# A change to a kernel

A Trainium2 kernel in Tile. Each change is traced through the code before it is run; then its result is given, and at the end why.

## The inputs

From the reference program:

~~~python
D_MODEL = 1024
BATCH = 1
SEQ = 512
DEPTH = 2
N_EVEN = (DEPTH + 1) // 2
N_ODD = DEPTH // 2
NORM_EPS = 1e-6
RG_WIDTH = D_MODEL
RG_HEADS = 8
RG_HEAD_DIM = RG_WIDTH // RG_HEADS
RG_CONV = 4
RG_C = 8.0
RG_CONV_LEFT = 2
SC_WIDTH = D_MODEL
SC_CONV = 3
SC_CONV_LEFT = 1
EVEN_IN = 2 * RG_WIDTH + 4 * SC_WIDTH
EVEN_MIX = RG_WIDTH + SC_WIDTH
GLA_HEADS = 4
GLA_KEY = D_MODEL // 2
GLA_VAL = D_MODEL
GLA_DK = GLA_KEY // GLA_HEADS
GLA_DV = GLA_VAL // GLA_HEADS
GLA_RANK = 16
GLA_NORMALIZER = 16.0
GLA_CHUNK = 64
ODD_IN = 2 * GLA_KEY + 2 * GLA_VAL + 2 * GLA_RANK
N_A_LAYERS = DEPTH // 2
N_B_LAYERS = DEPTH - N_A_LAYERS
HEAD_DIM = 64
SB_HEADS = D_MODEL // HEAD_DIM
NSA_HEADS = D_MODEL // HEAD_DIM
NSA_KV_HEADS = 4
NSA_GROUP = NSA_HEADS // NSA_KV_HEADS
N_BRANCHES = 3
ROPE_DIMS = HEAD_DIM // 4
ROPE_THETA = 500000.0
D_FF = -(-8 * D_MODEL // (3 * 256)) * 256
Q_BLOCK = 128
SEL_Q_BLOCK = 64
CMP_BLOCK = 32
CMP_STRIDE = 16
CMP_HIDDEN = 4 * HEAD_DIM
SEL_BLOCK = 64
def setup_inputs(seed=0):
    out = dict(first_inputs(seed))
    for name, value in second_inputs(seed + 1).items():
        if name != "x":
            out[name + "_2"] = value
    return out
def setup_inputs(seed=0):
    import zlib
    import numpy as np
    out = dict(_drawn_inputs(seed))
    spreads = {}
    factors = {'rg_gate_b': 8.0,
     'ffn1_norm_2': 8.0,
     'mix_norm_2': 6.218,
     'ffn2_norm_2': 8.0,
     'kv_norm_2': 8.0,
     'nsa_k_norm_2': 8.0,
     'cmp_pos_k_2': 8.0,
     'cmp_pos_v_2': 36.208,
     'nsa_q_norm_2': 8.0}
    for name, (base, spread) in spreads.items():
        noise = np.random.default_rng([zlib.crc32(name.encode()), seed]).standard_normal(out[name].shape)
        drawn = base * np.exp(spread * noise) if base else spread * noise
        out[name] = __import__('jax').numpy.asarray(drawn.astype(out[name].dtype))
    for name, factor in factors.items():
        out[name] = (out[name] * factor).astype(out[name].dtype)
    return out
~~~

## The kernel

This version passes the check below. Parts that the changes do not touch are left out, as marked.

~~~python
from contextlib import ExitStack
import numpy as np
import concourse.bass as bass
import concourse.tile as tile
from concourse import mybir
F32 = mybir.dt.float32
F32R = mybir.dt.float32r
AF = mybir.ActivationFunctionType
OP = mybir.AluOpType
AX = mybir.AxisListType
PSUM = bass.MemoryType.PSUM
T = 512
WS = 2
FULL = slice(None)
HALVES = [slice(0, 256), slice(256, 512)]
EPS = 1e-6
NEG = -1e30
_COLS = [
    ("even_pre", 8), ("even_post", 8), ("odd_pre", 8), ("odd_post", 8),
    ("ffn1_0", 8), ("ffn1_1", 8), ("mix_0", 8), ("mix_1", 8), ("ffn2_0", 8), ("ffn2_1", 8), ("kv", 8),
    ("conv_w", 32), ("conv_b", 8), ("sc_w", 24), ("gate_b", 32), ("lam", 16), ("b_gate", 8),
    ("pos_k", 16), ("pos_v", 16),
]
COL = {}
# ... lines 25 to 28 left out
NCOL = _n
_CC = [("ident", 128), ("one", 2), ("eps", 2), ("half", 2)]
_CG = [("low", 128), ("upp", 128), ("reset", 512)]
_CS = [("tri", 128), ("neg", 128), ("past", 128)]
_CN = [("causal", 512), ("cos", 32), ("sin", 32), ("ccos", 8), ("csin", 8), ("cmask", 128), ("anyv", 4), ("bmask", 4)]
def _offsets(cols):
    o, n = {}, 0
    for k, w in cols:
        o[k] = (n, w)
        n += w
    return o, n
class Table:
    def __init__(self, t, cols):
        self.t, (self.o, self.n) = t, _offsets(cols)
    def __getitem__(self, k):
        n, w = self.o[k]
        return self.t[:, n:n + w]
class Kernel:
    def __init__(self, tc, A, start=None, stop=None):
        self.tc, self.nc, self.A, self.start, self.stop = tc, tc.nc, A, start, stop
    def tmp(self, w=512, dt=F32, name="tmp"):
        return self.tp.tile([128, w], dt, tag="tmp" if dt == F32 else "tmpr", name=name)
    def wload(self, src, n=2048):
        nc = self.nc
        ws = self.sb.tile([128, n], F32, tag="ws", name="ws")
        wh = self.sb.tile([128, n], F32R, tag="wh", name="wh")
        wl = self.sb.tile([128, n], F32R, tag="wl", name="wl")
        with self.tc.high_priority():
            nc.sync.dma_start(ws, src)
            for a in range(0, n, 1024):
                b = min(a + 1024, n)
                nc.scalar.activation(wh[:, a:b], ws[:, a:b], AF.Copy)
                nc.vector.tensor_tensor(wl[:, a:b], ws[:, a:b], wh[:, a:b].bitcast(F32), OP.subtract)
        return wh, wl
    def mm3(self, ps, L, R, start, stop):
        mm = self.nc.tensor.matmul
        mm(ps, L[0], R[0], start=start, stop=False)
        mm(ps, L[0], R[1], start=False, stop=False)
        mm(ps, L[1], R[0], start=False, stop=stop)
    def hilo(self, src, hi, lo):
        self.nc.scalar.activation(hi, src, AF.Copy)
        self.nc.vector.tensor_tensor(lo, src, hi.bitcast(F32), OP.subtract)
    def proj(self, w, x, width=256, nk=8, ms=None):
        wh, wl = w
        ms = range(width // 128) if ms is None else ms
        out = [self.pj.tile([128, T], F32, tag="pj", name="pj") for _ in ms]
        for ps, m in zip(out, ms):
            for k in range(nk):
                s = slice(k * width + m * 128, k * width + m * 128 + 128)
                self.mm3(ps, (wh[:, s], wl[:, s]), (x[0][:, k, :], x[1][:, k, :]), k == 0, k == nk - 1)
        return out
    def proj_t(self, w, x, tt):
        wh, wl = w
        ps = self.pj.tile([128, 256], F32, tag="pj", name="pjt")
        s = slice(tt * 128, tt * 128 + 128)
        for k in range(8):
            c = slice(k * 256, k * 256 + 256)
            self.mm3(ps, (x[0][:, k, s], x[1][:, k, s]), (wh[:, c], wl[:, c]), k == 0, k == 7)
        return ps
    def sq_acc(self, N, src, m, s=FULL):
        nc = self.nc
        if m == 0:
            if s.start in (None, 0):
                N["acc"] = self.sb.tile([128, T], F32, tag="acc", name="acc")
            nc.scalar.activation(N["acc"][:, s], src, AF.Square)
        else:
            q = self.sb.tile([128, T], F32, tag="sq", name="sq")
            nc.scalar.activation(q[:, s], src, AF.Square)
            nc.gpsimd.tensor_tensor(N["acc"][:, s], N["acc"][:, s], q[:, s], OP.add)
    def rstd(self, N, s=FULL):
        nc = self.nc
        if s.start in (None, 0):
            N["R"] = self.sb.tile([128, T], F32, tag="R", name="R")
# ... lines 102 to 104 left out
        ps = self.pss.tile([128, T], F32, tag="ss", name="ss")[:, s]
# ... lines 106 to 111 left out
    def newton(self, ms, y, t, table=True):
        nc = self.nc
        if table:
            nc.scalar.activation(y, ms, AF.Abs_reciprocal_sqrt)
        else:
            nc.scalar.activation(y, ms, AF.Ln)
            nc.scalar.activation(y, y, AF.Exp, scale=-0.5)
        nc.vector.tensor_tensor(t, ms, y, OP.mult)
        nc.vector.tensor_tensor(t, t, y, OP.mult)
        nc.vector.tensor_scalar(t, t, -0.5, 1.5, op0=OP.mult, op1=OP.add)
    def r_tok(self, R):
        nc = self.nc
        ps = self.pss.tile([128, 4, 128], F32, tag="ss", name="rt")
        for j in range(4):
            nc.tensor.transpose(ps[:, j, :], R[:, 128 * j:128 * j + 128], self.ident)
        r = self.sb.tile([128, 4], F32, tag="rtok", name="rtok")
        nc.vector.tensor_copy(r, ps[:, :, 0])
        return r
    def xg_new(self):
        return (self.sb.tile([128, 8, T], F32R, tag="xh", name="xh"),
                self.sb.tile([128, 8, T], F32R, tag="xl", name="xl"))
    def xg(self, xg, m, g, s=FULL):
        nc = self.nc
        gc = self.prm[:, COL[g] + m:COL[g] + m + 1]
        nc.scalar.activation(xg[0][:, m, s], self.h[m][:, s], AF.Copy, scale=gc)
        nc.vector.scalar_tensor_tensor(xg[1][:, m, s], self.h[m][:, s], gc, xg[0][:, m, s].bitcast(F32),
                                       op0=OP.mult, op1=OP.subtract)
    def finish(self, m, g, s=FULL):
        if g is None:
            self.nc.sync.dma_start(self.A["out"][:, m, s], self.h[m][:, s])
            return
        if m == 0 and s.start in (None, 0):
            self.xn, self.N = self.xg_new(), {}
        self.xg(self.xn, m, g, s)
        self.sq_acc(self.N, self.h[m][:, s], m, s)
    def post(self, N, x, tag, g, nxt, s):
        nc = self.nc
        for m in range(8):
            gc = self.prm[:, COL[g] + m:COL[g] + m + 1]
            t = self.tp.tile([128, 256], F32, tag=tag, name="xs")
            nc.sync.dma_start(t, x[:, m, s])
            h = self.h[m][:, s]
            nc.vector.scalar_tensor_tensor(h, h, gc, N["R"][:, s], op0=OP.mult, op1=OP.mult)
            nc.gpsimd.tensor_tensor(h, t, h, OP.add)
            self.finish(m, nxt, s)
    def out_post(self, chunks, Y, x, tag, g, nxt):
        nc = self.nc
        W, N = [self.wload(c) for c in chunks], {}
        A, B = HALVES
        def out(m, s):
            wh, wl = W[m // 4]
            ps = self.pj.tile([128, T], F32, tag="pj", name="y")
            for k in range(4):
                c = slice(k * 512 + m % 4 * 128, k * 512 + m % 4 * 128 + 128)
                self.mm3(ps[:, s], (wh[:, c], wl[:, c]), [t[:, s] for t in Y[k]], k == 0, k == 3)
            nc.vector.tensor_tensor(self.h[m][:, s], ps[:, s], self.h[m][:, s], OP.add)
            self.sq_acc(N, self.h[m][:, s], m, s)
# ... lines 169 to 179 left out
    def out_part(self, m, w, Y, first):
        wh, wl = w
        ps = self.pj.tile([128, T], F32, tag="pj", name="y")
        for k in range(4):
            c = slice(k * 512 + m % 4 * 128, k * 512 + m % 4 * 128 + 128)
            self.mm3(ps, (wh[:, c], wl[:, c]), Y[k], k == 0, k == 3)
        if first:
            self.nc.scalar.activation(self.h[m], ps, AF.Copy)
        else:
            self.nc.vector.tensor_tensor(self.h[m], ps, self.h[m], OP.add)
    def begin(self, ws, x):
        out = [[self.pj.tile([128, T], F32, tag="pj", name="pj") for _ in range(2)] for _ in ws]
# ... lines 192 to 203 left out
    def run(self):
        tc, nc, A = self.tc, self.nc, self.A
        with ExitStack() as stack:
            sb0 = stack.enter_context(tc.tile_pool(name="sb", bufs=1))
            self.dr = stack.enter_context(tc.tile_pool(name="dr", bufs=1, space=bass.MemoryType.DRAM))
# ... lines 209 to 211 left out
            cc = sb0.tile([128, _offsets(_CC)[1]], F32, name="cc")
            self.h = [sb0.tile([128, T], F32, name=f"h{m}") for m in range(8)]
            self.prm = sb0.tile([128, NCOL], F32, name="prm")
# ... lines 215 to 222 left out
            self.ones = sb0.tile([128, 128], F32R, name="ones")
# ... lines 224 to 242 left out
    def even(self):
        tc, nc, A, prm = self.tc, self.nc, self.A, self.prm
        x, N = self.xn, self.N
        def col(k, j):
            return prm[:, COL[k] + j:COL[k] + j + 1]
        with tc.tile_pool(name="ev", bufs=1, reuse_waits="tile") as p0, tc.tile_pool(name="evp", bufs=1, space=PSUM, reuse_waits="tile") as pp:
# ... lines 249 to 251 left out
            def et():
                return p.tile([128, T], F32, tag="et", name="et")
            sm = p.tile([128, 8, 16], F32, tag="sm", name="sm")
# ... lines 255 to 271 left out
            hb = p0.tile([128, 32], F32, name="hb")
            nc.vector.tensor_scalar(hb, prm[:, COL["gate_b"]:COL["gate_b"] + 32], 0.5, None, op0=OP.mult)
            def scaled(ps, dst):
                nc.vector.tensor_tensor(dst, ps, N["R"], OP.mult)
            def conv(pad, n, w, m, bias, out):
                if bias is None:
                    nc.vector.tensor_scalar(out, pad[:, 0:T], col(w, m), None, op0=OP.mult)
                else:
                    nc.vector.tensor_scalar(out, pad[:, 0:T], col(w, m), bias, op0=OP.mult, op1=OP.add)
                for k in range(1, n):
                    nc.vector.scalar_tensor_tensor(out, pad[:, k:k + T], col(w, 8 * k + m), out,
                                                   op0=OP.mult, op1=OP.add)
            def padded(left, n):
                t = p.tile([128, 516], F32, tag="pad", name="pad")
                nc.gpsimd.memset(t[:, 0:left], 0.0)
                nc.gpsimd.memset(t[:, left + T:T + n - 1], 0.0)
                return t
            def gates(c, gw, ua, ur, sz, yh, yl):
                ths, as_, tis = [], [], []
                t2 = p.tile([128, 2, T], F32, tag="e2", name="t2")
                for d in range(2):
                    for i in range(2):
                        ps = self.pj.tile([128, T], F32, tag="g", name="g")
# ... lines 295 to 319 left out
            def silu2(ps):
                z = et()
                scaled(ps, z)
                sz = p.tile([128, T], F32, tag="sz", name="sz")
                nc.scalar.activation(sz, z, AF.Tanh, scale=0.5)
                nc.vector.scalar_tensor_tensor(sz, sz, 1.0, z, op0=OP.add, op1=OP.mult)
                return sz
            Y = gw = None
            for i in range(4):
# ... lines 329 to 331 left out
                Y = [(p.tile([128, T], F32R, tag="yh", name="yh"), p.tile([128, T], F32R, tag="yl", name="yl"))
# ... lines 333 to 336 left out
                for m in range(2):
# ... lines 338 to 340 left out
                    ua = p.tile([128, T], F32, tag="ua", name="ua")
                    c = 2 * i + m
                    conv(pad, 4, "conv_w", c, col("conv_b", c), ua)
                    ur = (p.tile([128, T], F32R, tag="uar", name="uh"), p.tile([128, T], F32R, tag="uar", name="ul"))
# ... lines 345 to 383 left out
            self.resid = self.dr.tile([128, 8, T], F32, name="resid")
            for m in range(8):
                nc.sync.dma_start(self.resid[:, m, :], self.h[m])
    def odd(self):
        tc, nc, A, prm = self.tc, self.nc, self.A, self.prm
        x, N = self.xn, self.N
        with tc.tile_pool(name="od", bufs=1, reuse_waits="tile") as p0, \
                tc.tile_pool(name="odp", bufs=1, space=PSUM, reuse_waits="tile") as pp:
# ... lines 392 to 394 left out
            cg = p0.tile([128, _offsets(_CG)[1]], F32, name="cg")
# ... lines 396 to 398 left out
            def blocks(t):
                return t.rearrange("p (b t) -> p b t", t=128)
            def low_rank():
                wh, wl = self.wload(A["od_lr"], 256)
                ps = ps_.tile([128, T], F32, tag="pj", name="lr")
# ... lines 404 to 408 left out
                lrs = p0.tile([128, T], F32R, name="lrs")
# ... lines 410 to 412 left out
                ws = self.sb.tile([128, 2, T], F32, tag="ws", name="wgs")
# ... lines 414 to 417 left out
                wt = self.sb.tile([128, 2, T], F32R, tag="wh", name="wgh")
                wg = p0.tile([128, 2, T], F32R, name="wg")
# ... lines 420 to 423 left out
            def decay(h, d):
                ps = ps_.tile([128, T], F32, tag="z", name="z")
# ... lines 426 to 436 left out
                sm = p.tile([128, 3, 4], F32, tag="sm", name="sm")
# ... lines 438 to 445 left out
            def scaled(q, k, e, u):
                nc.vector.tensor_tensor(e, q, e, OP.mult)
                nc.vector.tensor_tensor(u, k, u, OP.mult)
                Q, K = ([p.tile([128, T], F32R, tag="tmpr", name="gq") for _ in range(2)] for _ in range(2))
                self.hilo(u, *K)
                self.hilo(e, *Q)
                return Q, K
            def scores(d, u, Q, K):
                pt = ps_.tile([128, 4, 128], F32, tag="c", name="kt")
                for j in range(4):
                    nc.tensor.transpose(pt[:, j, :], u[:, 128 * j:128 * j + 128], self.ident)
                KT = [p.tile([128, 4, 128], F32R, tag="tmpr", name="gt") for _ in range(2)]
                self.hilo(pt, *KT)
                ps = ps_.tile([128, 4, 128], F32, tag="c", name="A")
# ... lines 460 to 466 left out
            def states(d, KT, V, sm):
                S, out = None, {}
                order = [0, 1, 2, 3] if d == 0 else [3, 2, 1, 0]
                for a, j in enumerate(order[:3]):
                    ps = ps_.tile([128, 256], F32, tag="c", name="U")
                    self.mm3(ps, (KT[0][:, j, :], KT[1][:, j, :]), V[j], True, True)
                    Sn = p.tile([128, 256], F32, tag="S", name="S")
# ... lines 474 to 478 left out
                    S = Sn
                    n = order[a + 1]
                    f = sm[:, 0, n:n + 1]
                    Sh, Sl = (p.tile([128, 256], F32R, tag="Sh", name="Sh") for _ in range(2))
# ... lines 483 to 486 left out
            def values(h):
                w, V = self.wload(A["od_v"][h]), []
                for j in range(4):
                    ps = self.proj_t(w, x, j)
                    f = rt[:, j:j + 1]
                    vh, vl = (p.tile([128, 256], F32R, tag=t, name=t) for t in ("vh", "vl"))
                    nc.scalar.activation(vh, ps, AF.Copy, scale=f)
                    nc.vector.scalar_tensor_tensor(vl, ps, f, vh.bitcast(F32), op0=OP.mult, op1=OP.subtract)
                    V.append((vh, vl))
                return V
            def gate(h):
                w = self.wload(A["od_r"][h])
                gr = p.tile([128, 4, 256], F32, tag="gr", name="gr")
                for j in range(4):
                    ps = self.proj_t(w, x, j)
                    nc.vector.tensor_scalar(gr[:, j, :], ps, rt[:, j:j + 1], None, op0=OP.mult)
                nc.scalar.activation(gr, gr, AF.Silu)
                tc.keep_in_program_order(nc.scalar.preload_act_table_set("natural_log_exp_and_others"))
                nc.gpsimd.tensor_tensor(gr, gr, og[:, None, :].to_broadcast([128, 4, 256]), OP.mult)
                return gr
            def outputs(AT, V, Qs, Ss):
                st = p.tile([128, 4, 4], F32, tag="sm", name="st")
                pos = []
                for j in range(4):
                    if j % 2 == 0:
                        po = ps_.tile([128, 2, 256], F32, tag="o", name="o")
# ... lines 513 to 518 left out
                    sq = p.tile([128, 256], F32, tag="o", name="sq")
# ... lines 520 to 526 left out
            def gated(pos, y, gr):
                pt = [ps_.tile([128, 4, 128], F32, tag="c", name="ot") for _ in range(2)]
                for j in range(4):
                    o = p.tile([128, 256], F32, tag="o", name="o")
# ... lines 531 to 533 left out
                O = []
                for e in range(2):
                    oh = p.tile([128, 4, 128], F32R, tag="oh", name="oh")
                    ol = p.tile([128, 4, 128], F32R, tag="ol", name="ol")
# ... lines 538 to 540 left out
            def queries(hp):
# ... lines 542 to 544 left out
                for m in range(2):
                    q = p.tile([128, T], F32, tag="qk", name="q")
                    nc.vector.scalar_tensor_tensor(q, pq[m], 128.0 ** -0.5, N["R"], op0=OP.mult, op1=OP.mult)
                    qk.append([q])
                for m in range(2):
                    pk = self.proj(wk, x, ms=[m])[0]
                    k = p.tile([128, T], F32, tag="qk", name="k")
# ... lines 552 to 557 left out
            E = [decay(0, d) for d in range(2)]
            V = values(0)
            O = []
            for h in range(4):
# ... lines 562 to 570 left out
                AT = [p.tile([128, T], F32R, tag="tmpr", name="at") for _ in range(2)]
# ... lines 572 to 576 left out
                if h < 3:
                    E = [decay(h + 1, d) for d in range(2)]
                pos, y = outputs(AT, V, Q, Ss)
                if h < 3:
                    V = values(h + 1)
                O += gated(pos, y, gr)
                if h == 1:
# ... lines 584 to 587 left out
                    O = []
            self.out_post([A["od_out"][1, n] for n in range(2)], O, self.resid, "S", "odd_post", "ffn1_0")
    def sb_mixer(self):
        tc, nc, A = self.tc, self.nc, self.A
        x, N = self.xn, self.N
        with tc.tile_pool(name="sa", bufs=1, reuse_waits="tile") as p0, \
                tc.tile_pool(name="sap", bufs=1, space=PSUM, reuse_waits="tile") as pp:
# ... lines 595 to 597 left out
            cs = p0.tile([128, 384], F32, name="cs")
            nc.sync.dma_start(cs, A["cs"])
            csr = p0.tile([128, 256], F32R, name="csr")
            nc.vector.tensor_copy(csr, cs[:, :256])
            tri, neg = csr[:, :128], csr[:, 128:]
            O = []
            banks = [[(0, 0, 512)], [(1, 0, 384), (3, 384, 128)], [(2, 0, 256)]]
            place = {kb: (i, c, w) for i, bank in enumerate(banks) for kb, c, w in bank}
            def logs(q, kh, kl):
                zs, Ls = [], []
                for bank in banks:
                    W = sum(w for _, _, w in bank)
                    z = ps_.tile([128, T], F32, tag="z", name="z")
# ... lines 611 to 616 left out
                    u, L = (p.tile([128, T], F32, tag="tmp", name="lt") for _ in range(2))
# ... lines 618 to 624 left out
                    lh, ll = (p.tile([128, T], F32R, tag="tmpr", name="lr") for _ in range(2))
# ... lines 626 to 629 left out
            def rest(hd, V, zs, Ls):
                ws = []
                for bank, z in zip(banks, zs):
                    W = sum(w for _, _, w in bank)
# ... lines 634 to 641 left out
                    u = p.tile([128, T], F32, tag="wt", name="wt")
                    nc.scalar.activation(u[:, :W], z[:, :W], AF.Exp)
                    wh, wl = (p.tile([128, T], F32R, tag="wr", name="wr") for _ in range(2))
                    self.hilo(u[:, :W], wh[:, :W], wl[:, :W])
                    ws.append((wh, wl))
                o = ps_.tile([64, T], F32, tag="o", name="o")
# ... lines 648 to 652 left out
                if hd % 2 == 0:
                    O.append((p.tile([128, T], F32R, tag="oh", name="oh"), p.tile([128, T], F32R, tag="ol", name="ol")))
# ... lines 655 to 657 left out
            def st():
                return p.tile([128, T], F32R, tag="st", name="st")
            def values(i):
                w, V = self.wload(A["sb_v"][i]), []
                for j in range(4):
                    ps = self.proj_t(w, x, j)
                    f = rt[:, j:j + 1]
                    vh, vl = (p.tile([128, 256], F32R, tag=t, name=t) for t in ("vh", "vl"))
                    nc.scalar.activation(vh, ps, AF.Copy, scale=f)
                    nc.vector.scalar_tensor_tensor(vl, ps, f, vh.bitcast(F32), op0=OP.mult, op1=OP.subtract)
                    V.append((vh, vl))
                return V
            def pair(pr):
                w = self.wload(A["sb_qk"][pr])
                if pr == 0:
                    pq, pk = self.begin([w], x)[0]
                    tc.keep_in_program_order(nc.scalar.preload_act_table_set("natural_log_exp_and_others"))
                else:
                    pq, pk = self.proj(w, x)
                q, k = self.tmp(), self.tmp()
                nc.vector.scalar_tensor_tensor(q, pq, 0.125, N["R"], op0=OP.mult, op1=OP.mult)
                nc.vector.tensor_tensor(k, pk, N["R"], OP.mult)
                return self.stack(q, k, st)
            def out(hf):
                for n in range(2):
                    wh, wl = self.wload(A["sb_out"][hf, n])
                    for m in range(4):
                        ps = ps_.tile([128, T], F32, tag="pj", name="y")
                        for k in range(4):
                            s = slice(k * 512 + m * 128, k * 512 + m * 128 + 128)
                            self.mm3(ps, (wh[:, s], wl[:, s]), O[4 * hf + k], k == 0, k == 3)
                        h = self.h[4 * n + m]
                        nc.vector.tensor_tensor(h, ps, h, OP.add)
                        if hf:
                            self.finish(4 * n + m, "ffn2_0")
            P = pair(0)
            rt = self.r_tok(N["R"])
            nxt = logs(*P[0])
            Vn = values(0)
            for hd in range(16):
                cur = nxt
                if hd % 4 == 0:
                    V = Vn
                if hd < 15:
                    if hd % 2:
                        P = pair(hd // 2 + 1)
                    nxt = logs(*P[(hd + 1) % 2])
                rest(hd, V, *cur)
                if hd == 7:
# ... lines 707 to 710 left out
    def stack(self, q, k, st):
        nc = self.nc
        out = []
        for e in range(2):
# ... lines 715 to 720 left out
            if k is not None:
# ... lines 722 to 725 left out
                nc.vector.tensor_tensor(kl[b], k[a], kh[a].bitcast(F32), OP.subtract)
            out.append((qs, kh, kl))
        return out
    def bcast(self, pool, src, n, name):
        t = pool.tile([128, n], F32, name=name)
        self.nc.sync.dma_start(t, bass.AP(tensor=src.tensor, offset=src.offset, ap=[[0, 128], [1, n]]))
        return t
    def norm_rope(self, x, sq, groups, heads, gain, cos, sin, sm, rp):
        nc = self.nc
        n = groups * heads
        xv = x.rearrange("p t h d -> p (t h) d")
        nc.scalar.activation(sq, xv, AF.Square)
        ss, ms, y, t = (sm[:, j, :n] for j in range(4))
        nc.vector.tensor_reduce(ss, sq, AX.X, OP.add)
        nc.vector.tensor_scalar(ms, ss, 1.0 / 64, EPS, op0=OP.mult, op1=OP.add)
        self.newton(ms, y, t)
        nc.vector.tensor_tensor(y, y, t, OP.mult)
        nc.vector.tensor_tensor(xv, xv, y[:, :, None].to_broadcast([128, n, 64]), OP.mult)
        nc.gpsimd.tensor_tensor(xv, xv, gain[:, None, :].to_broadcast([128, n, 64]), OP.mult)
        c = cos[:, :, None, :].to_broadcast([128, groups, heads, 8])
        s = sin[:, :, None, :].to_broadcast([128, groups, heads, 8])
        x1, x2 = x[:, :, :, 0:8], x[:, :, :, 8:16]
        a, b = (rp[:, j] for j in range(2))
        nc.vector.tensor_tensor(a, x1, s, OP.mult)
        nc.vector.tensor_tensor(b, x2, s, OP.mult)
        nc.vector.tensor_tensor(x1, x1, c, OP.mult)
        nc.vector.tensor_tensor(x2, x2, c, OP.mult)
        nc.vector.tensor_tensor(x1, x1, b, OP.subtract)
        nc.vector.tensor_tensor(x2, x2, a, OP.add)
    def heads_t(self, p, w, x, rt, gain, cos, sin):
        nc = self.nc
        xt = p.tile([128, 4, 4, 64], F32, tag="xt", name="xt")
        for j in range(4):
            ps = self.proj_t(w, x, j)
            nc.vector.tensor_scalar(xt[:, j].rearrange("p h d -> p (h d)"), ps, rt[:, j:j + 1], None, op0=OP.mult)
        sq = p.tile([128, 16, 64], F32, tag="xsq", name="xsq")
        sm = p.tile([128, 4, 16], F32, tag="sm", name="sm")
        rp = p.tile([128, 2, 4, 4, 8], F32, tag="rp", name="rp")
        self.norm_rope(xt, sq, 4, 4, gain, cos, sin, sm, rp)
        out = []
        for e in range(2):
            pt = self.pj.tile([128, 4, 128], F32, tag="t", name="pt")
            for j in range(4):
                nc.tensor.transpose(pt[:, j, :], xt[:, j, 2 * e:2 * e + 2, :].rearrange("p h d -> p (h d)"), self.ident)
            out.append(pt.rearrange("p t d -> p (t d)"))
        return out
    def consts_n(self, p0):
        cn = p0.tile([128, _offsets(_CN)[1]], F32, name="cn")
        self.nc.sync.dma_start(cn, self.A["cn"])
        cn = Table(cn, _CN)
        return cn, cn["cos"].rearrange("p (t d) -> p t d", d=8), cn["sin"].rearrange("p (t d) -> p t d", d=8)
    def shared_kv(self):
        tc, nc, A, prm = self.tc, self.nc, self.A, self.prm
        x, N = self.xn, self.N
        pk = self.stack_.enter_context(tc.tile_pool(name="kvp", bufs=1))
        self.kc = [pk.tile([128, 128], F32R, name=f"kc{i}") for i in range(2)]
        self.vc = [pk.tile([128, 4, 64], F32R, name=f"vc{i}") for i in range(2)]
        self.ks = self.dr.tile([2, 2, 128, T], F32, name="ks")
        self.vs = self.dr.tile([2, 4, 128, 256], F32, name="vs")
        with tc.tile_pool(name="kv", bufs=1, reuse_waits="tile") as p0, tc.tile_pool(name="kvq", bufs=1, space=PSUM, reuse_waits="tile") as pp:
            p = Bufs(p0, {"tmp": 6, "tmpr": 2, "xt": 2, "xsq": 1, "sm": 2, "rp": 2, "xs": 2, "xp": 6, "ht": 2})
            self.tp = p
            self.pj = self.pss = Bufs(pp, {"pj": 3, "hid": 1, "c": 2, "t": 1, "ss": 1})
            cn, cos, sin = self.consts_n(p0)
            gains = [self.bcast(p0, A["k_norm"][i:i + 1], 64, f"kg{i}") for i in range(3)]
            raw = []
            for i in range(2):
                w = self.wload(A["kv_w"][i])
                pm = self.proj(w, x) if i else self.begin([w], x)[0]
                xs = p.tile([128, 4, 544], F32, tag="xs", name="xs")
                nc.gpsimd.memset(xs[:, :, 511:544], 0.0)
                R = N["R"]
                for m in range(2):
                    for e in range(2):
                        a = slice(64 * e, 64 * e + 64)
                        nc.vector.tensor_tensor(xs[:64, 2 * m + e, :T], pm[m][a], R[a], OP.mult)
                        nc.vector.tensor_tensor(xs[64:, 2 * m + e, :T - 1], pm[m][a, 1:], R[a, 1:], OP.mult)
                raw.append(xs)
            rt = self.r_tok(R)
            def values(br):
                w = self.wload(A["kv_w"][3 + 2 * br])
                for j in range(4):
                    ps = self.proj_t(w, x, j)
                    t = self.tmp(256)
                    nc.scalar.activation(t, ps, AF.Copy, scale=rt[:, j:j + 1])
                    nc.sync.dma_start(self.vs[br, j], t)
            def keys(br):
                w = self.wload(A["kv_w"][2 + 2 * br])
                for e, pt in enumerate(self.heads_t(p, w, x, rt, gains[1 + br], cos, sin)):
                    t = self.tmp()
                    nc.scalar.activation(t, pt, AF.Copy)
                    nc.sync.dma_start(self.ks[br, e], t)
            for i, kind in enumerate("kv"):
                values(i)
                xs = raw[i]
                ps = self.pj.tile([128, 256], F32, tag="hid", name="hid")
                for c in range(2):
                    w1 = self.wload(A[f"c{kind}_w1"][c])
                    for q in range(8):
                        b = 8 * c + q
                        pos = prm[:, COL[f"pos_{kind}"] + b:COL[f"pos_{kind}"] + b + 1]
                        xb = xs[:, :, 2 * b:2 * b + 512:16]
                        xh = p.tile([128, 4, 32], F32R, tag="xp", name="xph")
                        xl = p.tile([128, 4, 32], F32R, tag="xp", name="xpl")
# ... lines 830 to 833 left out
                        self.mm3(ps, f, (w1[0][:, s], w1[1][:, s]), b == 0, b == 15)
                hid = self.tmp(256)
                nc.scalar.activation(hid, ps, AF.Silu)
                pt = self.pj.tile([128, 2, 128], F32, tag="c", name="ht")
# ... lines 838 to 841 left out
                if kind == "k":
                    hh, hl = self.tmp(256, F32R), self.tmp(256, F32R)
                    self.hilo(pt.rearrange("p e n -> p (e n)"), hh, hl)
                    po = self.pj.tile([128, 64], F32, tag="c", name="kc")
# ... lines 846 to 848 left out
                    kc, sq = self.tmp(128), self.tmp(64)
                    nc.vector.tensor_copy(kc[:, :64], po)
                    sm = p.tile([128, 4, 16], F32, tag="sm", name="smc")
                    rp = p.tile([128, 2, 1, 1, 8], F32, tag="rp", name="rpc")
                    k4 = kc[:, :64].rearrange("p (a b d) -> p a b d", a=1, b=1)
                    self.norm_rope(k4, sq[:, None, :], 1, 1, gains[0], cn["ccos"][:, None, :], cn["csin"][:, None, :],
                                   sm, rp)
                    nc.vector.tensor_copy(kc[:, 64:], kc[:, :64])
                    pc = self.pj.tile([128, 128], F32, tag="c", name="kct")
                    nc.tensor.transpose(pc, kc, self.ident)
                    self.hilo(pc, *self.kc)
                else:
                    hh = p.tile([128, 2, 4, 4, 32], F32R, tag="ht", name="hh")
                    hl = p.tile([128, 2, 4, 4, 32], F32R, tag="ht", name="hl")
# ... lines 863 to 865 left out
                    po = self.pj.tile([128, 4, 64], F32, tag="c", name="vc")
# ... lines 867 to 876 left out
    def nsa(self):
        tc, nc, A = self.tc, self.nc, self.A
        x, N = self.xn, self.N
        with tc.tile_pool(name="ns", bufs=1, reuse_waits="tile") as p0, \
                tc.tile_pool(name="nsp", bufs=1, space=PSUM, reuse_waits="tile") as pp:
            p = self.tp = Bufs(p0, {"tmp": 3, "tmpr": 5, "xt": 1, "P": 2, "sm": 2, "rp": 1, "qst": 8, "kst": 6, "v": 4,
                                    "sc": 3, "c1": 4, "oh": 1, "ol": 1}, {"xsq": "P"})
            ps_ = self.pj = self.pss = Bufs(pp, {"pj": 2, "S": 2, "t": 2, "o": 2}, {"ss": "o"})
            cn, cos, sin = self.consts_n(p0)
            qg = self.bcast(p0, A["q_norm"], 64, "qg")
            nc.vector.tensor_scalar(qg, qg, 0.125, None, op0=OP.mult)
            gates = p0.tile([128, 4, 48], F32, name="gates")
            def st(tag):
                return lambda: p.tile([128, T], F32R, tag=tag, name=tag)
            def gating():
                wh, wl = self.wload(A["ns_gate"], 384)
                ps = ps_.tile([128, T], F32, tag="pj", name="gate")
# ... lines 894 to 896 left out
                self.rstd(N)
                t = self.tmp()
                nc.scalar.activation(t[:48], ps[:48], AF.Copy)
                rt = self.r_tok(N["R"])
                pt = ps_.tile([128, 4, 48], F32, tag="pj", name="gt")
# ... lines 902 to 906 left out
            def group(g):
                w = self.wload(A["ns_q"][g])
                qs = []
                for pt in self.heads_t(p, w, x, rt, qg, cos, sin):
                    qs += [t[0] for t in self.stack(pt, None, st("qst"))]
                ks, vs = [], []
                a = slice(64 * (g % 2), 64 * (g % 2) + 64)
                b = slice(64 - 64 * (g % 2), 128 - 64 * (g % 2))
                for br in range(2):
                    t = self.tmp()
                    nc.sync.dma_start(t[a], self.ks[br, g // 2, a])
                    kh, kl = st("kst")(), st("kst")()
                    nc.scalar.activation(kh[a], t[a], AF.Copy)
                    nc.scalar.activation(kh[b], t[a], AF.Copy)
                    nc.vector.tensor_tensor(kl[a], t[a], kh[a].bitcast(F32), OP.subtract)
                    nc.vector.tensor_tensor(kl[b], t[a], kh[a].bitcast(F32), OP.subtract)
                    ks.append((kh, kl))
                    t = self.tmp(256)
                    tv = t.rearrange("p (j d) -> p j d", j=4)
                    nc.sync.dma_start(tv, self.vs[br, :, :, 64 * g:64 * g + 64].rearrange("j p d -> p j d"))
                    v = [p.tile([128, 4, 64], F32R, tag="v", name="v") for _ in range(2)]
                    self.hilo(tv, *v)
                    vs.append(v)
                return qs, ks, vs
            def compressed(g, qs):
                sc = p.tile([128, T], F32, tag="sc", name="sc")
                for r in range(4):
                    ps = ps_.tile([128, T], F32, tag="S", name="Sc")
                    for i in range(2):
                        nc.tensor.matmul(ps[:32], self.kc[i][:, 32 * g:32 * g + 32], qs[r], start=i == 0, stop=i == 1)
                    nc.scalar.activation(sc[32 * r:32 * r + 32], ps[:32], AF.Copy)
                pt = ps_.tile([128, 4, 128], F32, tag="t", name="ct")
                for j in range(4):
                    nc.tensor.transpose(pt[:, j, :], sc[:, 128 * j:128 * j + 128], self.ident)
                pc = p.tile([128, 4, 4, 32], F32, tag="sc", name="pc")
                msk = cn["cmask"].rearrange("p (j n) -> p j n", j=4)[:, :, None, :].to_broadcast([128, 4, 4, 32])
                nc.vector.tensor_tensor(pc, pt.rearrange("p j (r n) -> p j r n", r=4), msk, OP.add)
                c1 = p.tile([128, 4, 16], F32, tag="c1", name="c1")
                mx, l, f = (c1[:, i, :] for i in range(3))
                pv = pc.rearrange("p j r n -> p (j r) n")
                nc.vector.tensor_reduce(mx, pv, AX.X, OP.max)
                nc.vector.tensor_tensor(pv, pv, mx[:, :, None].to_broadcast([128, 16, 32]), OP.subtract)
                nc.scalar.activation(pv, pv, AF.Exp)
                nc.vector.tensor_reduce(l, pv, AX.X, OP.add)
                nc.vector.reciprocal(f, l)
                f4 = f.rearrange("p (j r) -> p j r", r=4)
                nc.vector.tensor_tensor(f4, f4, gates[:, :, 4 * g:4 * g + 4], OP.mult)
                nc.vector.tensor_tensor(f4, f4, cn["anyv"][:, :, None].to_broadcast([128, 4, 4]), OP.mult)
                nc.vector.tensor_tensor(pv, pv, f[:, :, None].to_broadcast([128, 16, 32]), OP.mult)
                pt = ps_.tile([128, 4, 128], F32, tag="t", name="pct")
                for j in range(4):
                    nc.tensor.transpose(pt[:, j, :], pc[:, j].rearrange("p r n -> p (r n)"), self.ident)
                C = [p.tile([128, 4, 128], F32R, tag="sc", name="ch") for _ in range(2)]
                self.hilo(pt, *C)
                return C
            def weights(g, qb, br, G):
                qs, ks, _ = G
                nk = 128 * qb + 128
                P = p.tile([128, 4, T], F32, tag="P", name="P")
                c1 = p.tile([128, 4, 4], F32, tag="c1", name="c1s")
                mx, ng, l, f = (c1[:, i, :] for i in range(4))
                for r in range(4):
                    ps = ps_.tile([128, T], F32, tag="S", name="S")
                    for i in range(2):
                        nc.tensor.matmul(ps[:, :nk], qs[r][:, nk - 128:nk], ks[br][i][:, :nk], start=i == 0, stop=i == 1)
                    nc.vector.tensor_tensor_reduce(P[:, r, :nk], ps[:, :nk], cn["causal"][:, T - nk:], 1.0, -3e38,
                                                   OP.add, OP.max, mx[:, r:r + 1])
                nc.vector.tensor_scalar(ng, mx, -1.0, None, op0=OP.mult)
                for r in range(4):
                    nc.scalar.activation(P[:, r, :nk], P[:, r, :nk], AF.Exp, bias=ng[:, r:r + 1], accum_out=l[:, r:r + 1])
                nc.vector.reciprocal(f, l)
                gi = 16 * (br + 1) + 4 * g
                nc.vector.tensor_tensor(f, f, gates[:, qb, gi:gi + 4], OP.mult)
                for r in range(4):
                    nc.vector.tensor_scalar(P[:, r, :nk], P[:, r, :nk], f[:, r:r + 1], None, op0=OP.mult)
                return [P[:, r, :] for r in range(4)]
            def product(g, qb, br, G, P, C, o):
                of = o.rearrange("p r q -> p (r q)")
                if br == 0:
                    e = [self.tmp(dt=F32R) for _ in range(2)]
                    bm = cn["bmask"][:, :, None].to_broadcast([128, 4, 128])
                    for t, c in zip(e, C):
                        nc.gpsimd.tensor_tensor(t.rearrange("p (r q) -> p r q", r=4),
                                                c[:, qb:qb + 1, :].bitcast(F32).to_broadcast([128, 4, 128]), bm, OP.mult)
                    self.mm3(of, (self.vc[0][:, g, :], self.vc[1][:, g, :]), e, True, False)
                vh, vl = G[2][br]
                for kb in range(qb + 1):
                    pt = ps_.tile([128, 4, 128], F32, tag="t", name="pt")
                    for r in range(4):
                        nc.tensor.transpose(pt[:, r, :], P[r][:, 128 * kb:128 * kb + 128], self.ident)
                    th, tl = self.tmp(dt=F32R), self.tmp(dt=F32R)
                    self.hilo(pt.rearrange("p r q -> p (r q)"), th, tl)
                    self.mm3(of, (vh[:, kb, :], vl[:, kb, :]), (th, tl), False, br == 1 and kb == qb)
                if br == 1:
                    for e in range(2):
                        a = slice(64 * e, 64 * e + 64)
                        self.hilo(o[:, e::2, :], *[t[a, 2 * (g % 2):2 * (g % 2) + 2, 128 * qb:128 * qb + 128] for t in O])
            def out(hf):
                for n in range(2):
                    wh, wl = self.wload(A["ns_out"][hf, n])
                    for m in range(4):
                        ps = ps_.tile([128, T], F32, tag="pj", name="y")
                        for k in range(4):
                            s = slice(k * 512 + m * 128, k * 512 + m * 128 + 128)
                            self.mm3(ps, (wh[:, s], wl[:, s]), (O[0][:, k, :], O[1][:, k, :]), k == 0, k == 3)
                        h = self.h[4 * n + m]
                        nc.vector.tensor_tensor(h, ps, h, OP.add)
                        if hf:
                            self.finish(4 * n + m, "ffn2_1")
            rt = gating()
            G = Gn = group(0)
            C = Cn = compressed(0, G[0])
            steps = [(g, qb, br) for g in range(4) for qb in range(4) for br in range(2)]
            nxt = weights(*steps[0], G)
            O = o = None
            for i, (g, qb, br) in enumerate(steps):
                P = nxt
                if (qb, br) == (0, 0):
                    G, C = Gn, Cn
                    if g % 2 == 0:
                        O = [p.tile([128, 4, T], F32R, tag=t, name=t) for t in ("oh", "ol")]
                if (qb, br) == (1, 1) and g < 3:
                    Gn = group(g + 1)
                if (qb, br) == (3, 0) and g < 3:
                    Cn = compressed(g + 1, Gn[0])
                if i < 31:
                    nxt = weights(*steps[i + 1], Gn if steps[i + 1][0] > g else G)
                if br == 0:
                    o = ps_.tile([64, 4, 128], F32, tag="o", name="o")
                product(g, qb, br, G, P, C, o)
                if (qb, br) == (3, 1) and g % 2:
                    out(g // 2)
    def ffn(self, f, nxt):
        tc, nc, A = self.tc, self.nc, self.A
        x, N = self.xn, self.N
        with tc.tile_pool(name=f"ffn{f}", bufs=1, reuse_waits="tile") as p0, \
                tc.tile_pool(name=f"ffnp{f}", bufs=1, space=PSUM, reuse_waits="tile") as pp:
            p = self.tp = Bufs(p0, {"uh": 6, "ul": 6, "ft": 6, "tmp": 4, "tmpr": 2})
            self.pj = self.pss = Bufs(pp, {"pj": 7, "ss": 1})
            c = 0
            for hf, n in ((0, 6), (1, 5)):
                U = []
                for j in range(n):
                    wa = self.wload(A[f"ffn_in{f}"][2 * c])
                    wb = self.wload(A[f"ffn_in{f}"][2 * c + 1])
                    uh = p.tile([128, 2, T], F32R, tag="uh", name="uh")
                    ul = p.tile([128, 2, T], F32R, tag="ul", name="ul")
                    pa, pb = self.begin([wa, wb], x) if c == 0 else (None, None)
                    for m in range(2):
                        a_ = pa[m] if pa else self.proj(wa, x, ms=[m])[0]
                        b_ = pb[m] if pb else self.proj(wb, x, ms=[m])[0]
                        a = p.tile([128, T], F32, tag="ft", name="a")
                        nc.vector.tensor_tensor(a, a_, N["R"], OP.mult)
                        s = p.tile([128, T], F32, tag="ft", name="s")
                        nc.scalar.activation(s, a, AF.Silu)
                        u = p.tile([128, T], F32, tag="ft", name="u")
                        nc.vector.tensor_tensor(u, b_, s, OP.mult)
                        self.hilo(u, uh[:, m, :], ul[:, m, :])
                    U.append((uh, ul))
                    c += 1
                for m in range(8):
                    wh, wl = self.wload(A[f"ffn_out{f}{hf}"][m], 256 * n)
                    ps = self.pj.tile([128, T], F32, tag="pj", name="y")
                    for k in range(2 * n):
                        s = slice(128 * k, 128 * k + 128)
                        uh, ul = U[k // 2]
                        self.mm3(ps, (wh[:, s], wl[:, s]), (uh[:, k % 2, :], ul[:, k % 2, :]), k == 0, k == 2 * n - 1)
                    t = p.tile([128, T], F32, tag="ft", name="yt")
                    nc.vector.scalar_tensor_tensor(t, ps, 0.5, N["R"], op0=OP.mult, op1=OP.mult)
                    nc.vector.tensor_tensor(self.h[m], self.h[m], t, OP.add)
                    if hf:
                        self.finish(m, nxt)
class Bufs:
    def __init__(self, pool, bufs, same={}):
        self.pool, self.bufs, self.same = pool, bufs, same
    def tile(self, shape, dt, tag, name):
        tag = self.same.get(tag, tag)
        return self.pool.tile(shape, dt, tag=tag, name=name, bufs=self.bufs[tag])
def _cols(w, width=256):
    k, n = w.shape
    return w.reshape(k // 128, 128, n // width, width).transpose(2, 1, 0, 3).reshape(n // width, 128, -1)
def _feat(v):
    return v.reshape(-1, 128).T
def _rope(pos):
    inv = np.power(np.float32(500000.0), -np.arange(0, 16, 2, dtype=np.float32) / np.float32(16))
    ang = pos.astype(np.float32)[:, None] * inv.astype(np.float32)[None, :]
    return np.cos(ang).astype(np.float32), np.sin(ang).astype(np.float32)
def _constants():
# ... lines 1095 to 1104 left out
    cos, sin = _rope(t.reshape(-1))
    n = np.arange(32)
    ccos, csin = _rope(n * 16 + 31)
    valid = (n[None, None, :] * 16 + 31 <= t[:, :, None]) & (n < 31)
    cn = np.concatenate([
        causal, cos.reshape(128, 32), sin.reshape(128, 32), np.tile(ccos, (4, 1)), np.tile(csin, (4, 1)),
# ... lines 1111 to 1113 left out
def arrays(I):
    I = {k: np.asarray(v) for k, v in I.items()}
# ... lines 1116 to 1166 left out
def kernel(**inputs):
    import concourse.bacc as bacc
    from concourse.bass_utils import run_bass_kernel_spmd
    a = {f"in_{k}": v for k, v in arrays(inputs).items()}
    nc = bacc.Bacc("TRN2", target_bir_lowering=False, num_devices=1)
    A = {k[3:]: nc.dram_tensor(k, v.shape, mybir.dt.from_np(v.dtype), kind="ExternalInput").ap() for k, v in a.items()}
    A["out"] = nc.dram_tensor("out", (128, 8, T), F32, kind="ExternalOutput").ap()
    with tile.TileContext(nc) as tc:
        Kernel(tc, A).run()
    r = run_bass_kernel_spmd(nc, [a], core_ids=[0])
    y = np.asarray(r.results[0]["out"])
    return np.ascontiguousarray(y.transpose(2, 1, 0).reshape(1, T, 1024))
~~~

## The check

Each version is built for the chip and then run in the instruction-level simulator with its race detector on. The run must end, and the outputs must be finite and agree with the reference within bounds. A version can fail by a data race, a semaphore race, a deadlock, NaN or inf, wrong values, a read of memory that it has not written, or a refusal by the build. The simulator fills memory that was never written with NaN and refuses most reads of bytes that still belong to an earlier tile. Tile gives a tile its slot at its first write; tiles of one tag take their slots in the order in which the code first writes them, while other ready work may be reordered; a deadlock over slots is found when the kernel is built. The race detector takes semaphore waits and drains, with what follows from them, as order. Queue order serves between TensorE's matmuls and transposes, except in the row-tile case below; on another engine it does not order a compute instruction's write after an earlier compute instruction's read, whatever the distance. It also counts as data races, when nothing orders them, two engines on one PSUM bank and 32-partition quadrant, reads included; two matmuls from different row tiles of one tiling mode into one bank and quadrant; and two Pool instructions in which different Q7 cores both read or both write the same 16 partitions, the cores being counted from each operand's start partition. A wait on an engine's compute instruction covers its earlier compute instructions. Most reads of SBUF or PSUM bytes last written under another tensor's name are refused, padding included.

## Change 1, to the kernel above

~~~diff
--- before.py
+++ after.py
@@ -1017,10 +1017,10 @@
             G = Gn = group(0)
             C = Cn = compressed(0, G[0])
             steps = [(g, qb, br) for g in range(4) for qb in range(4) for br in range(2)]
-            nxt = weights(*steps[0], G)
+            nxt = [weights(*steps[0], G), weights(*steps[1], G)]
             O = o = None
             for i, (g, qb, br) in enumerate(steps):
-                P = nxt
+                P = nxt.pop(0)
                 if (qb, br) == (0, 0):
                     G, C = Gn, Cn
                     if g % 2 == 0:
@@ -1029,11 +1029,11 @@
                     Gn = group(g + 1)
                 if (qb, br) == (3, 0) and g < 3:
                     Cn = compressed(g + 1, Gn[0])
-                if i < 31:
-                    nxt = weights(*steps[i + 1], Gn if steps[i + 1][0] > g else G)
                 if br == 0:
                     o = ps_.tile([64, 4, 128], F32, tag="o", name="o")
                 product(g, qb, br, G, P, C, o)
+                if i < 30:
+                    nxt.append(weights(*steps[i + 2], Gn if steps[i + 2][0] > g else G))
                 if (qb, br) == (3, 1) and g % 2:
                     out(g // 2)
     def ffn(self, f, nxt):
~~~

### Trace

1. The diff, hunk by hunk.
 - Before the loop, `nxt` becomes a list of two results, `weights(*steps[0], G)` and `weights(*steps[1], G)`. Touched: pool tag "P" (`"P": 2`), "c1" (4), PSUM "S" (2).
 - `P = nxt` becomes `P = nxt.pop(0)`.
 - The call for step i+1, formerly before `product`, goes. After `product` comes `nxt.append(weights(*steps[i + 2], ...))` under `i < 30`.

2. Indices. The list starts with steps 0 and 1. Trip 0 pops 0 and appends 2; trip 29 appends 31; trips 30 and 31 only pop. All 32 steps are served in order, and no pop meets an empty list.

3. Is the right group passed to `weights`? At i=6 (0,3,0), step 8 is (1,0,0), so Gn is used; Gn was set at i=3. At i=7, step 9 is (1,0,1), again Gn. At i=8 `G, C = Gn, Cn`, and step 10 uses G. The last crossing, at i=22 and 23, works the same way. The operands are right.

4. Who holds the tag "P"? `weights` makes `P = p.tile([128, 4, T], F32, tag="P", name="P")`, and the map `{"xsq": "P"}` sends the `xsq` tile of `heads_t` to the same tag. Two slots serve both kinds. First writes in code order: xsq of `group(0)`, then P0, P1, and P2, P3, P4 after products 0, 1 and 2.

5. First trips. xsq(0) is last read by the `tensor_reduce` in `norm_rope`, so its slot is free for P1 while P0 holds the other. Trip 0: `product` transposes `P[r]`, P0 is released, and P2 takes its slot. Trips 1 and 2 go likewise with P3 and P4. Up to here two slots suffice.

6. Trip i=3 is (0,1,1), where `if (qb, br) == (1, 1) and g < 3` runs `group(1)` before `product`. Live then: P3, popped but not yet read, and P4, in the list. Both slots are taken. `group(1)` calls `heads_t`, whose `xsq` is the next tile of tag "P", first written by `nc.scalar.activation(sq, xv, AF.Square)`. It needs P3 or P4 released. P3 is read by the transposes of `product` on trip 3, P4 by those on trip 4, both later in the code. In the old order only P3 was live here, as `weights` for step 4 followed `group(1)`.

7. Could the scheduler run `product(3)` ahead of the blocked Square? Other ready work may be reordered, so the question is whether `product(3)` can be ready. Its reads of P3 are `nc.tensor.transpose(pt[:, r, :], P[r][...], self.ident)`, with `pt` from `ps_.tile(..., tag="t", name="pt")`. `heads_t` also takes `self.pj.tile([128, 4, 128], F32, tag="t", name="pt")`, and `ps_ = self.pj` in `nsa`, so it is the same tag. Tiles of one tag are first written in code order: both `pt` tiles of `heads_t` come before those of `product(3)`.

8. The `heads_t` transposes read `xt` after `norm_rope` has scaled and rotated it. That scaling uses `y`, computed from `ss`, reduced from `sq`. So they wait for the Square. The chain closes:
 - Square into xsq waits for P3's slot;
 - P3's release waits for the transposes of `product(3)` into tag "t";
 - those wait for the first write of the "t" tiles of `heads_t`;
 - those wait for `xt`, hence for the Square.
 Releasing P4 instead needs `product(4)`, still later on tag "t". A cycle over slots, independent of timing.

9. Remaining places.
 - "c1": `c1s` is consumed inside its own `weights` call, so four buffers are ample.
 - "S": each bank is read by `tensor_tensor_reduce` in the same call.
 - "kst" (6): group 1 needs four beside group 0's four; the last two wait for the br 0 keys of group 0, last read by `weights` for step 6. That call sits after product 4 and needs nothing made from those two tiles, so it adds no second cycle by itself.
 - No new operand, dtype or engine appears, and pool sizes do not change. `stack` and `gating` are partly left out, but neither bears on the cycle.

10. Weighing: values and indices are sound, and no unordered access was found. The cycle at i=3 between tags "P" and "t" is certain on every schedule and is met while the kernel is built. The forecast is a deadlock over slots.

Verdict before the run: it deadlocks (chance of passing: 3 in 100).

### Result

The version deadlocked.

~~~text
DeadlockException: Deadlock detected!
Tile v_17860 (needed by I-17862, InstActivation from kernel.py::69) is waiting for a slot of tag 'v' (without tag= or offset=, a tile's tag is its name) of pool 'ns' (bufs=4); all of that tag's slots are held by v_17421, v_17422, v_17435, v_17436.
Tile kst_17866 (needed by I-17868, InstActivation from kernel.py::919) is waiting for a slot of tag 'kst' (without tag= or offset=, a tile's tag is its name) of pool 'ns' (bufs=6); all of that tag's slots are held by kst_17413, kst_17414, kst_17427, kst_17428, kst_17852, kst_17853.
Tile tmp_18594 (needed by I-18595, InstDMACopy from kernel.py::917) is waiting for a slot of tag 'tmp' (without tag= or offset=, a tile's tag is its name) of pool 'ns' (bufs=3); all of that tag's slots are held by tmp_17858, tmp_17864, tmp_17872.
Tile wh_19094 (needed by I-19097, InstActivation from kernel.py::60) is waiting for a slot of tag 'wh' (without tag= or offset=, a tile's tag is its name) of pool 'sb' (bufs=2); all of that tag's slots are held by wh_18441, wh_19030.
Tile ws_20365 (needed by I-20368, InstDMACopy from kernel.py::57) is waiting for a slot of tag 'ws' (without tag= or offset=, a tile's tag is its name) of pool 'sb' (bufs=2); all of that tag's slots are held by ws_19093, ws_19314.
Tile xt_18448 (needed by I-18474, InstTensorScalarPtr from kernel.py::760) is waiting for a slot of tag 'xt' (without tag= or offset=, a tile's tag is its name) of pool 'ns' (bufs=1); all of that tag's slots are held by xt_17704.
Tile pjt_18501 (needed by I-18502, InstMatmult from kernel.py::65) is waiting for a slot of tag 'pj' of pool 'nsp' (bufs=2); all of that tag's slots are held by pjt_18449, pjt_18475.
Tile xsq_17809 (needed by I-17812, InstActivation from kernel.py::737) is waiting for a slot of tag 'P' of pool 'ns' (bufs=2); all of that tag's slots are held by P_17606, P_17667.
[cut]
~~~

## Trying a fix

Step 6 found this fault, and steps 7 and 8 close its cycle: xsq_17809, the Square at kernel.py::737, waits for tag 'P' (bufs=2), held by P_17606 and P_17667, which are P3 and P4. A repair must run `group` while only one P is live. The message is cut.

~~~diff
--- before.py
+++ after.py
@@ -1026,6 +1026,4 @@
                     if g % 2 == 0:
                         O = [p.tile([128, 4, T], F32R, tag=t, name=t) for t in ("oh", "ol")]
-                if (qb, br) == (1, 1) and g < 3:
-                    Gn = group(g + 1)
                 if (qb, br) == (3, 0) and g < 3:
                     Cn = compressed(g + 1, Gn[0])
@@ -1033,4 +1031,6 @@
                     o = ps_.tile([64, 4, 128], F32, tag="o", name="o")
                 product(g, qb, br, G, P, C, o)
+                if (qb, br) == (1, 1) and g < 3:
+                    Gn = group(g + 1)
                 if i < 30:
                     nxt.append(weights(*steps[i + 2], Gn if steps[i + 2][0] > g else G))
~~~

After `product(3)` only P4 is live, so xsq takes P3's slot and frees it for P5 after its reduce; trips 11 and 19 repeat this. No buffer is added. The late kst tiles wait for step 6's weights and the v tiles for products 6 and 7, none of which needs them. The same holds for later groups. Left-out lines of `stack` leave a small risk. Chance of passing: 90 in 100.

The patched version passed the check.

The run confirms that the reordered trips pass the check (no chip was used). The patch cures the fault with no buffer added: trip i still calls `weights` for step i + 2 after `product`, but only one P is live across `group(g + 1)`, as before the change. The longer lead stays across `compressed` and `out`; elsewhere the calls of `weights` and `product` come in the same code order as before the change. It gives up the code order in which `group(g + 1)` precedes `product` on trips 3, 11 and 19. The cause's "must run `group` while only one P is live" is too strong: a slot of its own for `xsq` would also break the cycle, if space allows.

## Why change 1 failed

Tiles of one tag are first written in code order, and `{"xsq": "P"}` makes `weights` and `heads_t` share two slots, so with P3 and P4 live the `xsq` tile of `group(1)` can be written only once one of them is released. In the kernel before the change `weights` for step 4 followed `group(1)`, so only P3 was live and `xsq` had the other slot.

On a chip. The build stops while the instructions are being ordered, so no program exists and nothing reaches a chip.

The trace in hindsight. Steps 6 to 8 decided it. These recounts hold: trip 29 appends step 31, steps 8 and 24 are the first of groups 1 and 3, and the old order left only P3 live at `group(1)`.

The result settles that the builder found no reordering out. Step 9 passed over tag `v`: group 1's `v` tiles wait for group 0's four, which are released by the products of steps 6 and 7. The patched version keeps `"v": 4` and `"kst": 6` and passes, so neither that wait nor the `kst` wait that step 9 did name is a cycle by itself. Step 9's remark on `stack` and `gating` concerns left-out lines, but the cycle does not rest on them.

To carry over. When a change keeps a tile live across more code, as an earlier prefetch does, count the live tiles of its tag at every other user of that tag, aliases such as `{"xsq": "P"}` included, and check whether the readers that would free a slot must wait for that user, through its result or through the write order of another shared tag.
